# A change to a kernel

A Trainium2 kernel in Tile for eight cores. Each change is traced through the code before it is run; then its result is given, and at the end why.

## The inputs

From the reference program:

~~~python
D_MODEL = 1024
BATCH = 1
SEQ = 256
DEPTH = 2
N_BRANCHES = 4
BRANCH_WIDTH = D_MODEL // N_BRANCHES
MOBA_HEADS = 4
MOBA_HEAD_DIM = BRANCH_WIDTH // MOBA_HEADS
MOBA_BLOCK = 256
MOBA_TOPK = 3
Q_BLOCK = 128
CONV_WIDTH = 3
POOL_WINDOWS = (2, 4, 8, 16)
POOL_GROUP = BRANCH_WIDTH // len(POOL_WINDOWS)
DIFF_HEADS = 4
DIFF_V_DIM = BRANCH_WIDTH // DIFF_HEADS
DIFF_QK_DIM = DIFF_V_DIM // 2
REL_BUCKETS = 32
REL_MAX_DIST = 128
N_ATTN_HEADS = MOBA_HEADS + DIFF_HEADS
N_MIX_SLICES = 10
W_IN_WIDTH = N_MIX_SLICES * BRANCH_WIDTH + N_BRANCHES * D_MODEL
D_FF_DENSE = 2816
N_EXPERTS = 8
TOP_K_EXPERTS = 2
D_FF_EXPERT = 3584
N_DENSE = (DEPTH + 1) // 2
N_MOE = DEPTH // 2
RMS_EPS = 1e-6
SUBLN_EPS = 1e-5
NEG_INF = -1e30
kernel_name = "hybrid_moba_conv_pool_diffattn_moe"
_drawn_inputs = setup_float32
def setup_float32(seed: int = 0) -> dict:
    key = jax.random.key(0)
    ks = jax.random.split(key, 20)
    def nrm(k, shape, scale):
        return jax.random.normal(k, shape, jnp.float32) * scale
    return {
        "x": nrm(ks[0], (BATCH, SEQ, D_MODEL), 1.0),
        "bias_table": nrm(ks[1], (REL_BUCKETS, N_ATTN_HEADS), 0.5),
        "mix_norm_g": 1.0 + nrm(ks[2], (DEPTH, D_MODEL), 0.05),
        "w_in": nrm(ks[3], (DEPTH, D_MODEL, W_IN_WIDTH), D_MODEL ** -0.5),
        "conv_w": nrm(ks[4], (DEPTH, CONV_WIDTH, BRANCH_WIDTH), CONV_WIDTH ** -0.5),
        "pool_w": nrm(ks[5], (DEPTH, len(POOL_WINDOWS), POOL_GROUP, POOL_GROUP), POOL_GROUP ** -0.5),
        "pool_scale": 1.0 + nrm(ks[6], (DEPTH, BRANCH_WIDTH), 0.1),
        "diff_lambda": nrm(ks[7], (DEPTH, 4, DIFF_QK_DIM), 0.1),
        "diff_subln_g": 1.0 + nrm(ks[8], (DEPTH, DIFF_V_DIM), 0.05),
        "branch_proj": nrm(ks[9], (DEPTH, N_BRANCHES, BRANCH_WIDTH, D_MODEL), BRANCH_WIDTH ** -0.5),
        "w_out": nrm(ks[10], (DEPTH, D_MODEL, D_MODEL), D_MODEL ** -0.5),
        "ffn_norm_g": 1.0 + nrm(ks[11], (DEPTH, D_MODEL), 0.05),
        "dense_w1": nrm(ks[12], (N_DENSE, D_MODEL, D_FF_DENSE), D_MODEL ** -0.5),
        "dense_w3": nrm(ks[13], (N_DENSE, D_MODEL, D_FF_DENSE), D_MODEL ** -0.5),
        "dense_w2": nrm(ks[14], (N_DENSE, D_FF_DENSE, D_MODEL), D_FF_DENSE ** -0.5),
        "moe_router": nrm(ks[15], (N_MOE, D_MODEL, N_EXPERTS), D_MODEL ** -0.5),
        "moe_w1": nrm(ks[16], (N_MOE, N_EXPERTS, D_MODEL, D_FF_EXPERT), D_MODEL ** -0.5),
        "moe_w3": nrm(ks[17], (N_MOE, N_EXPERTS, D_MODEL, D_FF_EXPERT), D_MODEL ** -0.5),
        "moe_w2": nrm(ks[18], (N_MOE, N_EXPERTS, D_FF_EXPERT, D_MODEL), D_FF_EXPERT ** -0.5),
        "final_norm_g": 1.0 + nrm(ks[19], (D_MODEL,), 0.05),
    }
def setup_float32(seed=0):
    import zlib
    import numpy as np
    out = dict(_drawn_inputs(seed))
    spreads = {}
    factors = {}
    for name, (base, spread) in spreads.items():
        noise = np.random.default_rng([zlib.crc32(name.encode()), seed]).standard_normal(out[name].shape)
        drawn = base * np.exp(spread * noise) if base else spread * noise
        out[name] = __import__('jax').numpy.asarray(drawn.astype(out[name].dtype))
    for name, factor in factors.items():
        out[name] = (out[name] * factor).astype(out[name].dtype)
    return out
def setup_inputs():
    return {k: jnp.asarray(v).astype(jnp.bfloat16) for k, v in setup_float32(0).items()}
~~~

## The kernel

This version passes the check below. Parts that the changes do not touch are left out, as marked.

~~~python
import math
import numpy as np
import concourse.bass as bass
from concourse import mybir
AX = ("core_a", "core_b", "hbm")
BF = mybir.dt.bfloat16
HF = mybir.dt.float16
F32 = mybir.dt.float32
FR = mybir.dt.float32r
ACT = mybir.ActivationFunctionType
ALU = mybir.AluOpType
X = mybir.AxisListType.X
RG = [list(range(8))]
NT = 256
CAP = 104
EPS = 1e-6
SUBLN_EPS = 1e-5
NEG = -1e30
def input_shard_spec():
    return {
        "bias_table": (None, AX),
        "conv_w": (None, None, AX),
# ... lines 23 to 36 left out
def _bucket(d):
    n = np.maximum(d, 0)
    nf = np.maximum(n, 16).astype(np.float32)
    large = 16 + (np.log(nf / np.float32(16)) / np.float32(math.log(8.0)) * np.float32(16)).astype(np.int32)
    large = np.minimum(large, 31)
    return np.where(n < 16, n, large)
def _tables():
# ... lines 44 to 55 left out
    cst = np.zeros((8, 128, 16), np.float32)
    li = [0.8 - 0.6 * math.exp(-0.3 * l) for l in range(2)]
    for c in range(8):
# ... lines 59 to 66 left out
        cst[c, :, 4] = c
        cst[c, :, 5] = isd * (1 - li[0])
        cst[c, :, 6] = isd * (1 - li[1])
        cst[c, :, 7] = 1 - isd
        cst[c, :, 8:10] = -0.5 * isd
    a = np.arange(128)
    c128 = np.zeros((128, 3, 128), np.float32)
# ... lines 74 to 77 left out
    iota = np.broadcast_to(np.arange(1, 153, dtype=np.float32), (128, 152)).copy()
    return oh, pm, cst, c128, iota, li
def kernel(tc, ins, outs):
    import ml_dtypes
    nc = tc.nc
    V, S, T, G, SY = nc.vector, nc.scalar, nc.tensor, nc.gpsimd, nc.sync
# ... lines 84 to 92 left out
    KB = 1024
    W0 = 112 * KB
    with tc.sbuf_pool(name="wp", bufs=1) as wp, tc.sbuf_pool(name="cp", bufs=1) as cp, \
            tc.sbuf_pool(name="gp", bufs=3) as gp, tc.sbuf_pool(name="ap", bufs=1) as ap, \
            tc.sbuf_pool(name="mo", bufs=1) as mo, tc.psum_pool(name="pp", bufs=8) as pp:
        cnt = [0]
        def ps(shape, dtype=F32):
            cnt[0] += 1
            n = 1
            for q in shape[1:]:
                n *= q
            t = pp.tile([128, 2048 // mybir.dt.size(dtype)], dtype, tag="ps", name=f"ps{cnt[0]}")
            v = t[0:shape[0], 0:n]
            if len(shape) == 3:
                v = v.rearrange("p (a b) -> p a b", a=shape[1])
            return v
        def tmp(shape, dtype, tag, pool=None):
            cnt[0] += 1
            return (pool or ap).tile(shape, dtype, tag=tag, name=f"{tag}_{cnt[0]}")
        places = {}
        tops = {"early": 88 * KB, "mix": 88 * KB, "ffn": 88 * KB, "moe": 88 * KB}
        def region(phase):
            def alloc(shape, dtype, tag):
                n = mybir.dt.size(dtype)
                for q in shape[1:]:
                    n *= q
                n = (n + 31) // 32 * 32
                key = (phase, tag)
                if key not in places:
                    places[key] = tops[phase]
                    tops[phase] += n
                    assert tops[phase] <= 112 * KB, (phase, tag, tops)
                cnt[0] += 1
                return wp.tile(shape, dtype, name=f"{tag}_{cnt[0]}", offset=places[key])
            return alloc
        early, mix, ffn, moe = (region(p) for p in ("early", "mix", "ffn", "moe"))
        def after(dma, inst):
            tc.add_manual_dep(dma.ins, inst.ins.name, mybir.DependencyInfo(mybir.DependencyClass.Sync, mybir.DependencyReason.DATA), reason="pace")
        xin = early([128, 2, 1024], BF, "xin")
        xv = ins["x"][0].rearrange("(i p) d -> p i d", p=128)
        for i in range(2):
            SY.dma_start(out=xin[:, i, :], in_=xv[:, i, :])
        c128 = cp.tile([128, 3, 128], BF, name="c128")
        S.dma_start(out=c128[:], in_=c128_d[:, :].rearrange("p (a b) -> p a b", a=3))
        ident, tri, flipm = (c128[:, j, :] for j in range(3))
        prm = early([32, 128], BF, "prm")
        V.memset(prm[:], 0.0)
        S.dma_start(out=prm[0:8, :], in_=ins["mix_norm_g"][0].rearrange("(k p) -> k p", p=128))
        ohs = early([33, 512], BF, "ohs")
        G.dma_start(out=ohs[:], in_=oh_d[:, :])
        tcol = early([33, 1], BF, "tcol")
        V.memset(tcol[32:33, :], NEG)
        G.dma_start(out=tcol[0:32, :], in_=ins["bias_table"][:, :])
        prm2 = early([32, 128], BF, "prm2")
        V.memset(prm2[:], 0.0)
        G.dma_start(out=prm2[1:3, :], in_=ins["ffn_norm_g"][:, :])
        G.dma_start(out=prm2[3:4, :], in_=ins["final_norm_g"][:].rearrange("(a p) -> a p", a=1))
        G.dma_start(out=prm2[4:10, 64:96], in_=ins["conv_w"][:, :, :].rearrange("l i c -> (l i) c"))
        G.dma_start(out=prm2[10:12, 96:128], in_=ins["pool_scale"][:, :])
        G.dma_start(out=prm2[12:14, 0:64], in_=ins["diff_subln_g"][:, :])
        dl = early([128, 2, 4, 32], BF, "dl")
        G.dma_start(out=dl[:], in_=ins["diff_lambda"][:, :, :].rearrange("l a d -> (l a d)").partition_broadcast(128))
        identh = cp.tile([128, 128], HF, name="identh")
        G.tensor_copy(identh[:], ident)
        iota = cp.tile([128, 152], HF, name="iota")
        rt_b = cp.tile([128, 8], BF, name="rt_b")
        onesb = cp.tile([128, 128], BF, name="onesb")
        V.memset(onesb[:], 1.0)
        onesr = cp.tile([128, 128], FR, name="onesr")
        V.tensor_copy(onesr[:], onesb[:])
        mhalf = cp.tile([128, 2], F32, name="mhalf")
        V.memset(mhalf[:], -0.5)
        warm = cp.tile([128, 1], F32, name="warm")
        S.activation(warm[:], mhalf[:, 0:1], ACT.Exp)
        W = {}
        def w_tile(name, shape, off):
            W[name] = wp.tile(shape, BF, name=name, offset=off)
            return W[name]
        gate_on = [None]
        def ld(out, in_):
            d = SY.dma_start(out=out, in_=in_)
            if gate_on[0] is not None:
                after(d, gate_on[0])
        def mix_tiles(l, off):
            for nm, shape, n in (("wqk", [128, 8, 128], 2048), ("wvp", [128, 8, 128], 2048), ("wcv", [128, 8, 96], 1536),
                                 ("wg", [128, 4, 8, 128], 8192), ("pj", [128, 8, 128], 2048), ("wo", [128, 8, 128], 2048), ("pw", [128, 32], 64)):
                w_tile(f"{nm}{l}", shape, off)
                off += n
            return off
        def load_qkv(l):
            w = ins["w_in"][l].rearrange("(k p) n -> p k n", p=128)
            base = (pid % 4) * 64 + (pid // 4) * 1792
            for j in range(3):
                ld(W[f"wqk{l}"][:, :, 64 * j:64 * j + 64] if j < 2 else W[f"wvp{l}"][:, :, 0:64], w[:, :, bass.ds(base + 256 * j, 64)])
            ld(W[f"wvp{l}"][:, :, 64:128], w[:, :, bass.ds((pid // 2) * 64 + 1536, 64)])
        def load_cv(l):
            w = ins["w_in"][l].rearrange("(k p) n -> p k n", p=128)
            for j in range(3):
                ld(W[f"wcv{l}"][:, :, 32 * j:32 * j + 32], w[:, :, bass.ds(pid * 32 + 768 + 256 * j, 32)])
            ld(W[f"pw{l}"][0:64, :], ins["pool_w"][l, 0])
        def load_g(l, bs):
            w = ins["w_in"][l].rearrange("(k p) n -> p k n", p=128)
            for b in bs:
                ld(W[f"wg{l}"][:, b, :, :], w[:, :, bass.ds(pid * 128 + 2560 + 1024 * b, 128)])
        def load_po(l):
            bp, pj = ins["branch_proj"][l], W[f"pj{l}"]
            for b, p0, h0, nr, nh in ((0, 0, 0, 4, 4), (3, 64, 0, 4, 4), (1, 0, 4, 8, 2), (2, 0, 6, 8, 2)):
                ld(pj[p0:p0 + 16 * nr, h0:h0 + nh, :], bp[b].rearrange("(q h) n -> q h n", h=nh))
            ld(W[f"wo{l}"][:], ins["w_out"][l].rearrange("(p k) n -> p k n", p=128))
        off = mix_tiles(0, W0)
        for nm, shape, n in (("d1", [128, 8, 352], 5632), ("d3", [128, 8, 352], 5632), ("d2", [128, 3, 1024], 6144)):
            w_tile(nm, shape, off)
            off += n
        mix_tiles(1, off)
        cst = cp.tile([128, 16], F32, name="cst")
        xo_b = early([128, 2, 128], BF, "xo_b")
        PM = wp.tile([128, 2, 256], BF, name="PM", offset=W0 + 55 * KB)
        def first_small():
            SY.dma_start(out=cst[:], in_=cst_d[bass.ds(pid, 1), :, :].rearrange("a p n -> (a p) n"))
            SY.dma_start(out=PM[:], in_=pm_d[bass.ds(pid, 1), :, :].rearrange("a p (i t) -> (a p) i t", i=2))
            SY.dma_start(out=prm2[0:1, :], in_=ins["mix_norm_g"][1:2, bass.ds(pid * 128, 128)])
            SY.dma_start(out=xo_b[:], in_=xv[:, :, bass.ds(pid * 128, 128)])
        load_qkv(0)
        first_small()
# ... lines 217 to 227 left out
        def half(which, q, h):
            lst, src, o = ((mw1, s1, 0), (mw2, s2, W0), (mw3, s3, 56 * KB))[which - 1]
            if lst[q] is None:
                shape = [128, 4, 1024] if which == 2 else [128, 8, 512]
                lst[q] = wp.tile(shape, BF, name=f"mw{which}_{q}", offset=o + 8 * KB * q)
            if which == 2:
                ld(lst[q][:, 2 * h:2 * h + 2, :], src[:, 4 * q + 2 * h:4 * q + 2 * h + 2, :])
            else:
                ld(lst[q][:, 4 * h:4 * h + 4, :], src[:, 4 * h:4 * h + 4, 512 * q:512 * q + 512])
        order = [(w, q, h) for q in range(7) for w in (1, 3) for h in range(2)] + [(2, q, h) for q in range(7) for h in range(2)]
        def moe_next(n):
            for _ in range(n):
                half(*order.pop(0))
        def at(inst):
            gate_on[0] = inst
        def warm_pe(src, n):
            pd = ps([128, 256])
            for _ in range(n):
                T.matmul(pd, lhsT=identh[:], rhs=src, start=True, stop=True)
        ss = cp.tile([128, 2], F32, name="ss0")
        junk = early([128, 1024], BF, "junk")
        for i in range(2):
            S.activation(junk[:], xin[:, i, :], ACT.Square, scale=1.0 / 32, accum_out=ss[:, i:i + 1])
        px = [ps([128, 512], BF).rearrange("p (k t) -> p k t", k=2) for _ in range(4)]
        for i in range(2):
            for k in range(8):
                T.transpose(px[k // 2][:, k % 2, 128 * i:128 * i + 128], xin[:, i, 128 * k:128 * k + 128], ident)
        pt = ps([128, 8], BF)
        T.transpose(pt, prm[0:8, :], ident[0:8, 0:8])
        g0 = cp.tile([128, 8], F32, name="g0")
        V.tensor_copy(g0[:], pt)
        pb = ps([1, 512])
        T.matmul(pb, lhsT=tcol[:], rhs=ohs[:], start=True, stop=True)
        brow = early([1, 512], BF, "brow")
        V.tensor_copy(brow[:], pb)
        BT = wp.tile([128, 2, 256], BF, name="BT", offset=W0 + 54 * KB)
        bw = brow[0:1, :]
        for i in (1, 0):
            n = 128 * (i + 1)
            S.dma_start(out=BT[:, i, 0:n], in_=bass.AP(tensor=bw.tensor, offset=bw.offset + 128 - 128 * i, ap=[list(bw.ap[0]), [1, 128], [1, n]]))
        rtok = tmp([128, 2], F32, "rtok")
        V.tensor_scalar(ss[:], ss[:], EPS, None, op0=ALU.add)
        G.tensor_tensor(rtok[:], ss[:], mhalf[:], op=ALU.pow)
        XG = tmp([128, 8, 256], HF, "gath", gp)
        for k in range(8):
            if k in (2, 4, 7):
                S.activation(XG[:, k, :], px[k // 2][:, k % 2, :], ACT.Copy, scale=g0[:, k:k + 1])
            else:
                V.tensor_scalar(XG[:, k, :], px[k // 2][:, k % 2, :], g0[:, k:k + 1], None, op0=ALU.mult)
        def bcast(rtok):
            dg = tmp([128, 2, 128], FR, "dg")
            pR = ps([128, 256])
            for i in range(2):
                V.tensor_scalar(dg[:, i, :], ident, rtok[:, i:i + 1], None, op0=ALU.mult)
                T.matmul(pR[:, 128 * i:128 * i + 128], lhsT=onesr[:], rhs=dg[:, i, :], start=True, stop=True)
            R = tmp([128, 256], F32, "R")
            S.copy(out=R[:], in_=pR)
            return R
        GM1, GF0, GF1, GFIN, CW, PSC, SLN = 0, 1, 2, 3, 4, 10, 12
        par = cp.tile([128, 32], F32, name="par")
        rt = cp.tile([128, 8], F32, name="rt")
        cdg = cp.tile([128, 2, 3, 32], HF, name="cdg")
        gsub = cp.tile([128, 2], F32, name="gsub")
        ls = cp.tile([128, 4], F32, name="ls")
        le = cp.tile([128, 4], F32, name="le")
        neglam = cp.tile([128, 2], F32, name="neglam")
        lamv = cp.tile([128, 2, 2], F32, name="lamv")
        V.memset(lamv[:], 1.0)
        xT = cp.tile([128, 256], F32, name="xT")
        xgo = cp.tile([128, 256], F32, name="xgo")
        gh = cp.tile([128, 4], F32, name="gh")
        lp = early([128, 4, 32], F32, "lp")
        G.tensor_tensor(lp[:].rearrange("p (l a) d -> p l a d", l=2), dl[:, :, 0::2, :], dl[:, :, 1::2, :], op=ALU.mult)
        def params():
            pt = ps([128, 32], BF)
            T.transpose(pt, prm2[:], ident[0:32, 0:32])
            V.tensor_copy(par[:], pt)
            V.tensor_reduce(ls[:], lp[:], axis=X, op=ALU.add)
            S.activation(le[:], ls[:], ACT.Exp)
            for l in range(2):
                V.tensor_tensor(neglam[:, l:l + 1], le[:, 2 * l + 1:2 * l + 2], le[:, 2 * l:2 * l + 1], op=ALU.subtract)
                V.tensor_scalar(lamv[:, l, 1:2], neglam[:, l:l + 1], -lam_init[l], cst[:, 2:3], op0=ALU.add, op1=ALU.mult)
            for j in range(6):
                G.tensor_scalar(cdg[64:96, j // 3, j % 3, :], identh[64:96, 64:96], par[64:96, CW + j:CW + j + 1], None, op0=ALU.mult)
        def params2():
            for l in range(2):
                V.tensor_scalar(gsub[:, l:l + 1], par[:, SLN + l:SLN + l + 1], cst[:, 5 + l:6 + l], cst[:, 7:8], op0=ALU.mult, op1=ALU.add)
            V.tensor_scalar(gh[:], par[:, 0:4], 0.5, None, op0=ALU.mult)
            px = ps([128, 256], BF)
            for i in range(2):
                T.transpose(px[:, 128 * i:128 * i + 128], xo_b[:, i, :], ident)
            S.copy(out=xT[:], in_=px)
            G.tensor_scalar(xgo[:], xT[:], par[:, GF0:GF0 + 1], None, op0=ALU.mult)
            G.tensor_copy(rt[:], rt_b[:])
        def gather(src, pat="R p f -> S p R f", **kw):
            dst = tmp([128, 8, 256], HF, "gath", gp)
            how = "rearrange" if "p S f" in pat.split("->")[0] else "repeat"
            with tc.collective(replica_groups=RG, shared_outs=[dst[:]], sems=1) as cc:
                inc = cc.remote_dma_broadcast_einops(dst[:], src, remote_sem=cc.sems[0], **{how: pat}, **kw)
                cc.wait_inc(cc.sems[0], inc, acquire=[dst[:]])
            return dst
        def residual(psrc):
            V.scalar_tensor_tensor(xT[:], in0=psrc, scalar=0.5, in1=xT[:], op0=ALU.mult, op1=ALU.add)
        def scaled(out, psrc, gcol):
            return V.scalar_tensor_tensor(out, in0=psrc, scalar=gh[:, gcol:gcol + 1], in1=xgo[:], op0=ALU.mult, op1=ALU.add)
        def prescale(gcol):
            V.tensor_scalar(xgo[:], xT[:], par[:, gcol:gcol + 1], None, op0=ALU.mult)
        def norm_hop(psrc, gcol, gnext):
            xg = tmp([128, 256], HF, "xg")
            scaled(xg[:], psrc, gcol)
            residual(psrc)
            sq = tmp([128, 256], BF, "sq")
            S.activation(sq[:], xT[:], ACT.Square, scale=1.0 / 32)
            pr = ps([128, 2])
            for i in range(2):
                T.matmul(pr[:, i:i + 1], lhsT=sq[:, 128 * i:128 * i + 128], rhs=onesb[:, 0:1], start=True, stop=True)
            warm_pe(xg[:], 10)
            row = tmp([128, 2], F32, "row")
            gC = V.tensor_scalar(row[:], pr, EPS / 8, None, op0=ALU.add)
            at(gC)
            if gcol == GF0:
                load_g(1, (1, 2, 3))
                load_po(1)
                moe_next(2)
            else:
                moe_next(8)
            xgT = tmp([128, 8, 256], HF, "gath", gp)
            rows = tmp([128, 8, 2], F32, "rows")
            with tc.collective(replica_groups=RG, shared_outs=[xgT[:], rows[:]], sems=2) as cc:
# ... lines 357 to 359 left out
                cc.wait_inc(cc.sems[1], i2, acquire=[rows[:]])
            prescale(gnext)
            rsum = tmp([128, 2], F32, "rsum")
            V.tensor_reduce(rsum[:], rows[:].rearrange("p r f -> p f r"), axis=X, op=ALU.add)
            rtok = tmp([128, 2], F32, "rtok")
            G.tensor_tensor(rtok[:], rsum[:], mhalf[:], op=ALU.pow)
            return xgT, rtok
        def mixer(l, XG, R, rtok):
# ... lines 368 to 372 left out
            if R is None:
                R = bcast(rtok)
# ... lines 375 to 377 left out
            Q = mix([64, 2, 256], HF, "Q")
            K = mix([64, 256], HF, "K")
            V.tensor_tensor(K[:], pq[64:128], R[64:128, :], op=ALU.mult)
            for m in range(2):
                V.scalar_tensor_tensor(Q[:, m, :], in0=pq[0:64], scalar=cst[0:64, m:m + 1], in1=R[0:64, :], op0=ALU.mult, op1=ALU.mult)
            sc = [ps([128, 2, 128]), ps([128, 2, 256])]
            for i in (1, 0):
                for m in range(2):
                    T.matmul(sc[i][:, m, :], lhsT=flipm, rhs=BT[:, i, 0:128 * (i + 1)], start=True, stop=False)
                    T.matmul(sc[i][:, m, :], lhsT=Q[:, m, 128 * i:128 * i + 128], rhs=K[:, 0:128 * (i + 1)], start=False, stop=True)
            if l == 0:
                params()
            nm = [mix([128, 2], F32, f"nm{i}") for i in range(2)]
            sm = [mix([128, 2], F32, f"sm{i}") for i in range(2)]
            E = [mix([128, 2, 128], HF, "E0"), mix([128, 2, 256], HF, "E1")]
            for i in (1, 0):
                V.tensor_reduce(nm[i][:], sc[i], axis=X, op=ALU.max, negate=True)
                for m in range(2):
                    S.activation(E[i][:, m, :], sc[i][:, m, :], ACT.Exp, bias=nm[i][:, m:m + 1], accum_out=sm[i][:, m:m + 1])
            pv = ps([128, 2, 128])
            for i in range(2):
                for k in range(8):
                    T.matmul(pv[:, i, :], lhsT=XG[:, k, 128 * i:128 * i + 128], rhs=wvp[:, k, :], start=k == 0, stop=k == 7)
            cv = mix([96, 3, 256], F32, "cv")
            u = mix([96, 258], HF, "u")
            G.memset(u[64:96, 0:2], 0.0)
            for j in (2, 0, 1):
                V.tensor_tensor(cv[64:96, j, :], pc[32 * j:32 * j + 32], R[32 * j:32 * j + 32, :], op=ALU.mult)
            VP = mix([128, 2, 128], HF, "VP")
            G.tensor_tensor(u[64:96, 2:258], cv[64:96, 2, :], cv[64:96, 0, :], op=ALU.mult)
            th = mix([128, 4, 256], HF, "th")
            def gates(h):
                pg = ps([128, 2, 256])
                for b in range(2):
                    for k in range(8):
                        T.matmul(pg[:, b, :], lhsT=wg[:, 2 * h + b, k, :], rhs=XG[:, k, :], start=k == 0, stop=k == 7)
                return pg
            def gate_act(h, pg):
                z = mix([128, 2, 256], F32, f"z{h}")
                for b in range(2):
                    V.tensor_tensor(z[:, b, :], pg[:, b, :], R[:], op=ALU.mult)
                S.activation(th[:, 2 * h:2 * h + 2, :], z[:], ACT.Tanh, scale=0.5)
            pg0 = gates(0)
            if l == 0:
                params2()
            rs = [mix([128, 2], F32, f"rs{i}") for i in range(2)]
            dm = [mix([128, 2, 128], HF, f"dm{i}") for i in range(2)]
            pa = [ps([128, 128]), ps([128, 2, 128])]
            AT = [mix([128, 128], HF, "AT0"), mix([128, 2, 128], HF, "AT1")]
            for i in (1, 0):
                V.reciprocal(rs[i][:], sm[i][:])
                V.tensor_tensor(rs[i][:], rs[i][:], lamv[:, l, :], op=ALU.mult)
                for m in range(2):
                    V.tensor_scalar(dm[i][:, m, :], identh[:], rs[i][:, m:m + 1], None, op0=ALU.mult)
                V.tensor_scalar(VP[:, 1 - i, :], pv[:, 1 - i, :], rtok[:, 1 - i:2 - i], None, op0=ALU.mult)
            for i in (1, 0):
                for kt in range(i + 1):
                    for m in range(2):
                        T.matmul(pa[1][:, kt, :] if i else pa[0], lhsT=E[i][:, m, 128 * kt:128 * kt + 128], rhs=dm[i][:, m, :], start=m == 0, stop=m == 1)
                if i:
                    S.copy(out=AT[1][:], in_=pa[1])
                else:
                    V.tensor_copy(AT[0][:], pa[0])
            po = ps([128, 2, 64])
            T.matmul(po[:, 1, :], lhsT=AT[1][:, 0, :], rhs=VP[:, 0, 0:64], start=True, stop=False)
            T.matmul(po[:, 1, :], lhsT=AT[1][:, 1, :], rhs=VP[:, 1, 0:64], start=False, stop=True)
            T.matmul(po[:, 0, :], lhsT=AT[0][:], rhs=VP[:, 0, 0:64], start=True, stop=True)
            warm_pe(AT[1][:].rearrange("p a b -> p (a b)"), 10)
            so = mix([128, 2], F32, "so")
            jk = mix([128, 64], BF, "jk")
            for i in (1, 0):
                S.activation(jk[:], po[:, i, :], ACT.Square, scale=0.125, accum_out=so[:, i:i + 1])
            V.tensor_scalar(so[:], so[:], SUBLN_EPS, None, op0=ALU.add)
            rr = mix([128, 2], F32, "rr")
            G.tensor_tensor(rr[:], so[:], cst[:, 8:10], op=ALU.pow)
            on = mix([128, 2, 64], HF, "on")
            V.tensor_copy(on[:], po)
            pl = ps([64, 256])
            for i in range(2):
                T.matmul(pl, lhsT=VP[:, i, 64:128], rhs=PM[:, i, :], start=i == 0, stop=i == 1)
            plb = mix([64, 256], HF, "plb")
            S.copy(out=plb[:], in_=pl)
            pcv = ps([128, 256])
            for j in range(3):
                T.matmul(pcv[64:96], lhsT=cdg[64:96, l, j, :], rhs=u[64:96, j:j + 256], start=j == 0, stop=j == 2, tile_position=(64, 64))
            V.tensor_tensor(mine[64:96, :], pcv[64:96], cv[64:96, 1, :], op=ALU.mult)
            py = ps([128, 256])
            T.matmul(py[96:128], lhsT=pw[0:64, :], rhs=plb[:], start=True, stop=True, tile_position=(0, 96))
            S.activation(mine[96:128, :], py[96:128], ACT.Copy, scale=par[96:128, PSC + l:PSC + l + 1])
            dn = mix([128, 2, 128], HF, "dn")
            pn = ps([64, 256])
            for i in range(2):
                V.tensor_scalar(dn[:, i, :], identh[:], rr[:, i:i + 1], None, op0=ALU.mult)
                T.matmul(pn[:, 128 * i:128 * i + 128], lhsT=on[:, i, :], rhs=dn[:, i, :], start=True, stop=True)
            gA = V.tensor_scalar(mine[0:64, :], pn, gsub[0:64, l:l + 1], None, op0=ALU.mult)
            at(gA)
            if l == 0:
                ld(W["d2"][:, 0:2, :], ins["dense_w2"][0, 0:256].rearrange("(k p) n -> p k n", p=128))
                ld(W["d2"][0:96, 2, :], ins["dense_w2"][0, 256:352])
                load_qkv(1)
            else:
                moe_next(2)
            Y = tmp([128, 8, 256], HF, "gath", gp)
            parts = ((64, 96, 4, 6, 2), (96, 128, 6, 8, 2), (0, 64, 0, 4, 4))
            with tc.collective(replica_groups=RG, shared_outs=[Y[:]], sems=3) as cc:
                incs = [cc.remote_dma_broadcast_einops(Y[:, h0:h1, :], mine[p0:p1, :], remote_sem=sem, repeat="R (p h) f -> S (R p) h f", sizes={"h": nh})
                        for sem, (p0, p1, h0, h1, nh) in zip(cc.sems, parts)]
                for sem, inc, (_, _, h0, h1, _) in zip(cc.sems, incs, parts):
                    cc.wait_inc(sem, inc, acquire=[Y[:, h0:h1, :]])
            pg1 = gates(1)
            gate_act(0, pg0)
            gate_act(1, pg1)
            pps = [ps([128, 2, 256]) for _ in range(2)]
            for b, (p0, p1, hs) in enumerate(((0, 64, range(4)), (0, 128, (4, 5)), (0, 128, (6, 7)), (64, 128, range(4)))):
                for h in hs:
                    T.matmul(pps[b // 2][:, b % 2, :], lhsT=pj[p0:p1, h, :], rhs=Y[p0:p1, h, :], start=h == hs[0], stop=h == hs[-1], tile_position=(p0, 0))
            mm = mix([128, 4, 256], HF, "mm")
            for h in range(2):
                V.scalar_tensor_tensor(mm[:, 2 * h:2 * h + 2, :], in0=th[:, 2 * h:2 * h + 2, :], scalar=1.0, in1=pps[h], op0=ALU.add, op1=ALU.mult)
            m2 = mix([128, 2, 256], HF, "m2")
            V.tensor_tensor(m2[:], mm[:, 0:2, :], mm[:, 2:4, :], op=ALU.add)
            mg = tmp([128, 256], HF, "mg")
            gB = V.tensor_tensor(mg[:], m2[:, 0, :], m2[:, 1, :], op=ALU.add)
            at(gB)
            if l == 0:
                load_cv(1)
                load_g(1, (0,))
            else:
                moe_next(2)
            warm_pe(mg[:], 13)
            MG = gather(mg[:], pat="R (p h) f -> S (R p) h f", sizes={"h": 8})
            pw_ = ps([128, 256])
            for k in range(8):
                T.matmul(pw_, lhsT=wo[:, k, :], rhs=MG[:, k, :], start=k == 0, stop=k == 7)
            return pw_
        def scatter_evac(parts, snd, add=False):
            for h in range(4):
                d = snd[:, 2 * h:2 * h + 2, :]
                if add:
                    r = V.tensor_tensor(d, parts[h], d, op=ALU.add)
                elif h % 2:
                    r = V.tensor_copy(d, parts[h])
                else:
                    r = S.copy(out=d, in_=parts[h])
            return r
        def reduce_hop(snd):
            RV = gather(snd[:], pat="R p S f -> S p R f")
            pr = ps([128, 256])
            for k in range(8):
                T.matmul(pr, lhsT=identh[:], rhs=RV[:, k, :], start=k == 0, stop=k == 7)
            return pr
        XG, rtok = norm_hop(mixer(0, XG, None, rtok), GF0, GM1)
        gT = ffn([128, 3, 256], HF, "gT")
        R = None
        for j in range(3):
            M = 128 if j < 2 else 96
            pa = ps([128, 2, 256])
            for w, d in enumerate(("d1", "d3")):
                for k in range(8):
                    T.matmul(pa[0:M, w, :], lhsT=W[d][:, k, 128 * j:128 * j + M], rhs=XG[:, k, :], start=k == 0, stop=k == 7)
                if R is None:
                    R = bcast(rtok)
            z = ffn([128, 2, 256], F32, f"z{j}")
            for w in range(2):
                V.tensor_tensor(z[0:M, w, :], pa[0:M, w, :], R[0:M, :], op=ALU.mult)
            t = ffn([128, 256], F32, f"tf{j}")
            S.activation(t[0:M, :], z[0:M, 0, :], ACT.Tanh, scale=0.5)
            V.scalar_tensor_tensor(t[0:M, :], in0=t[0:M, :], scalar=1.0, in1=z[0:M, 0, :], op0=ALU.add, op1=ALU.mult)
            V.tensor_tensor(gT[0:M, j, :], t[0:M, :], z[0:M, 1, :], op=ALU.mult)
        parts = []
        for h in range(4):
            po = ps([128, 2, 256])
            for e in range(2):
                m = 2 * h + e
                for j in range(3):
                    M = 128 if j < 2 else 96
                    T.matmul(po[:, e, :], lhsT=W["d2"][0:M, j, 128 * m:128 * m + 128], rhs=gT[0:M, j, :], start=j == 0, stop=j == 2)
            parts.append(po)
        snd = tmp([128, 8, 256], HF, "gath", gp)
        at(scatter_evac(parts, snd))
        moe_next(1)
        warm_pe(snd[:, 7, :], 18)
        XG, rtok = norm_hop(reduce_hop(snd), GM1, GF1)
        pr = mixer(1, XG, None, rtok)
        xg = moe([128, 256], F32, "xgf")
        residual(pr)
        scaled(xg[:], pr, GF1)
        sqf = moe([128, 256], BF, "sqf")
        S.activation(sqf[:], xT[:], ACT.Square, scale=1.0 / 32)
        xgb = tmp([128, 256], HF, "xg")
        V.tensor_copy(xgb[:], xg[:])
        prescale(GFIN)
        pt = ps([128, 256], HF)
        pl = ps([128, 2, 16])
        for i in range(2):
            T.matmul(pl[:, i, 0:8], lhsT=xg[:, 128 * i:128 * i + 128], rhs=rt[:], start=True, stop=True)
            T.matmul(pl[:, i, 8:9], lhsT=sqf[:, 128 * i:128 * i + 128], rhs=onesb[:, 0:1], start=True, stop=True)
        for i in range(2):
            T.transpose(pt[:, 128 * i:128 * i + 128], xgb[:, 128 * i:128 * i + 128], identh[:])
        lg = tmp([128, 2, 9], F32, "lg")
        V.tensor_copy(lg[:], pl[:, :, 0:9])
        tm = tmp([128, 256], HF, "xg")
        at(S.copy(out=tm[:], in_=pt))
        moe_next(len(order))
        XT = tmp([128, 8, 256], HF, "gath", gp)
        LG = cp.tile([128, 8, 18], F32, name="LG")
        with tc.collective(replica_groups=RG, shared_outs=[XT[:], LG[:]], sems=2) as cc:
            i2 = cc.remote_dma_broadcast_einops(LG[:], lg[:].rearrange("p a b -> p (a b)"), remote_sem=cc.sems[1], repeat="R p f -> S p R f")
# ... lines 586 to 588 left out
        lgs = cp.tile([128, 2, 9], F32, name="lgs")
        V.tensor_reduce(lgs[:].rearrange("p a b -> p (a b)"), LG[:].rearrange("p r f -> p f r"), axis=X, op=ALU.add)
        rm = cp.tile([128, 2], F32, name="rm")
        V.tensor_scalar(rm[:], lgs[:, :, 8], EPS, None, op0=ALU.add)
        G.tensor_tensor(rm[:], rm[:], mhalf[:], op=ALU.pow)
        m8 = cp.tile([128, 2, 8], F32, name="m8")
        ix = cp.tile([128, 2, 8], mybir.dt.uint32, name="ix")
# ... lines 596 to 598 left out
        eq = cp.tile([128, 2, 2], F32, name="eq")
        V.tensor_scalar(eq[:], ix[:, :, 0:2], cst[:, 4:5], None, op0=ALU.is_equal)
        mask = cp.tile([128, 2], F32, name="mask")
        V.tensor_reduce(mask[:], eq[:], axis=X, op=ALU.add)
        maskb = cp.tile([128, 2], BF, name="maskb")
        V.tensor_copy(maskb[:], mask[:])
# ... lines 605 to 610 left out
        pos = cp.tile([128, 2], F32, name="pos")
        V.tensor_tensor(pos[:], ppos[:, 0:2], mask[:], op=ALU.mult)
        ntok = cp.tile([1, 1], mybir.dt.int32, name="ntok")
        def sel_tile(c0, n, scal, tag):
            t = tmp([128, 2, n], HF, tag)
            p = pos
            if c0:
                p = tmp([128, 2], F32, tag + "p")
                V.tensor_scalar(p[:], pos[:], -float(c0), None, op0=ALU.add)
            for i in range(2):
                V.tensor_scalar(t[:, i, :], iota[:, 0:n], p[:, i:i + 1], scal[:, i:i + 1], op0=ALU.is_equal, op1=ALU.mult)
            return t
        sel0 = sel_tile(0, CAP, rm, "sel")
        V.tensor_copy(ntok[:], ppos[0:1, 2:3])
        dd = cp.tile([128, 2], F32, name="dd")
        V.tensor_tensor(dd[:], m8[:, :, 1], m8[:, :, 0], op=ALU.subtract)
        V.tensor_tensor(dd[:], dd[:], rm[:], op=ALU.mult)
        ee = cp.tile([128, 2], F32, name="ee")
        S.activation(ee[:], dd[:], ACT.Exp)
        w12 = cp.tile([128, 2, 2], F32, name="w12")
# ... lines 631 to 634 left out
        gate = cp.tile([128, 2], F32, name="gate")
        V.tensor_reduce(gate[:], eq[:], axis=X, op=ALU.add)
        def expert_pass(c0, C, sel):
            nf = 512 // C
            HG = mo.tile([128, 8, C], HF, name=f"HG{c0}", offset=8512)
# ... lines 640 to 659 left out
            GT = mo.tile([128, 28, C], HF, name=f"GT{c0}", offset=0)
            groups = [(f, min(nf, 28 - f)) for f in range(0, 28, nf)]
            for gi, (f0, n) in enumerate(groups):
# ... lines 663 to 668 left out
                t = mo.tile([128, nf, C], HF, name=f"mt{c0}_{gi}", offset=10944)
# ... lines 670 to 673 left out
            for ci, (a, M) in enumerate(chunks):
                Ysb = mo.tile([128, 1024], HF, name=f"Ysb{c0}_{ci}", offset=8512) if ci == 0 else tmp([24, 1024], HF, "Ysb1")
# ... lines 676 to 684 left out
            for h in range(4):
                po = ps([128, 2, 256])
                for e in range(2):
                    m = 2 * h + e
                    for ci, (a, M) in enumerate(chunks):
                        T.matmul(po[:, e, :], lhsT=Ys[ci][0:M, 128 * m:128 * m + 128], rhs=selT[ci][0:M, :], start=ci == 0, stop=ci == len(chunks) - 1)
                parts.append(po)
            return parts
        snd = tmp([128, 8, 256], HF, "gath", gp)
        scatter_evac(expert_pass(0, CAP, sel0), snd)
        nreg = nc.values_load(ntok[0:1, 0:1], min_val=0, max_val=256)
        with tc.If(nreg > CAP):
            scatter_evac(expert_pass(CAP, 256 - CAP, sel_tile(CAP, 256 - CAP, rm, "selo")), snd, add=True)
        pr = reduce_hop(snd)
        xgb = tmp([128, 256], HF, "xg")
        residual(pr)
        scaled(xgb[:], pr, GFIN)
        sqf = tmp([128, 256], BF, "sq")
        S.activation(sqf[:], xT[:], ACT.Square, scale=1.0 / 32)
        pt = ps([128, 256], HF)
        pl = ps([128, 2])
        for i in range(2):
            T.transpose(pt[:, 128 * i:128 * i + 128], xgb[:, 128 * i:128 * i + 128], identh[:])
        for i in range(2):
            T.matmul(pl[:, i:i + 1], lhsT=sqf[:, 128 * i:128 * i + 128], rhs=onesb[:, 0:1], start=True, stop=True)
        tm = tmp([128, 256], HF, "xg")
        S.copy(out=tm[:], in_=pt)
        lg = tmp([128, 2], F32, "lgf")
        V.tensor_scalar(lg[:], pl, EPS / 8, None, op0=ALU.add)
        XT2 = tmp([128, 8, 256], HF, "gath", gp)
        LG2 = cp.tile([128, 8, 2], F32, name="LG2")
# ... lines 716 to 720 left out
        l2 = cp.tile([128, 2], F32, name="l2")
        V.tensor_reduce(l2[:], LG2[:].rearrange("p r f -> p f r"), axis=X, op=ALU.add)
        rf = cp.tile([128, 2], F32, name="rf")
        G.tensor_tensor(rf[:], l2[:], mhalf[:], op=ALU.pow)
        fin = mo.tile([128, 2, 8, 128], BF, name="fin", offset=0)
        x2v = XT2[:].rearrange("p r (i d) -> p i r d", i=2)
        V.tensor_scalar(fin[:, 0], x2v[:, 0], rf[:, 0:1], None, op0=ALU.mult)
        V.tensor_scalar(fin[:, 1], x2v[:, 1], rf[:, 1:2], None, op0=ALU.mult)
        for i in range(2):
            (SY if i else S).dma_start(out=out[0, 128 * i:128 * i + 128, :], in_=fin[:, i].rearrange("p r d -> p (r d)"))
~~~

## The check

Each version is built for the chip and then run in the instruction-level simulator with its race detector on. The run must end, and the outputs must be finite and agree with the reference within bounds. A version can fail by a data race, a semaphore race, a deadlock, NaN or inf, wrong values, a read of memory that it has not written, or a refusal by the build. The simulator fills memory that was never written with NaN and refuses most reads of bytes that still belong to an earlier tile. Tile gives a tile its slot at its first write; tiles of one tag take their slots in the order in which the code first writes them, while other ready work may be reordered; a deadlock over slots is found when the kernel is built.

## Change 1, to the kernel above

~~~diff
--- before.py
+++ after.py
@@ -110,7 +110,7 @@
             cnt[0] += 1
             return (pool or ap).tile(shape, dtype, tag=tag, name=f"{tag}_{cnt[0]}")
         places = {}
-        tops = {"early": 88 * KB, "mix": 88 * KB, "ffn": 88 * KB, "moe": 88 * KB}
+        tops = {"early": 88 * KB, "mix": 88 * KB, "ffn": 88 * KB, "moe": 88 * KB, "setup": 110 * KB}
         def region(phase):
             def alloc(shape, dtype, tag):
                 n = mybir.dt.size(dtype)
@@ -121,11 +121,11 @@
                 if key not in places:
                     places[key] = tops[phase]
                     tops[phase] += n
-                    assert tops[phase] <= 112 * KB, (phase, tag, tops)
+                    assert tops[phase] <= (112 if phase == "setup" else 110) * KB, (phase, tag, tops)
                 cnt[0] += 1
                 return wp.tile(shape, dtype, name=f"{tag}_{cnt[0]}", offset=places[key])
             return alloc
-        early, mix, ffn, moe = (region(p) for p in ("early", "mix", "ffn", "moe"))
+        early, mix, ffn, moe, setup = (region(p) for p in ("early", "mix", "ffn", "moe", "setup"))
         def after(dma, inst):
             tc.add_manual_dep(dma.ins, inst.ins.name, mybir.DependencyInfo(mybir.DependencyClass.Sync, mybir.DependencyReason.DATA), reason="pace")
         xin = early([128, 2, 1024], BF, "xin")
@@ -143,14 +143,14 @@
         tcol = early([33, 1], BF, "tcol")
         V.memset(tcol[32:33, :], NEG)
         G.dma_start(out=tcol[0:32, :], in_=ins["bias_table"][:, :])
-        prm2 = early([32, 128], BF, "prm2")
+        prm2 = setup([32, 128], BF, "prm2")
         V.memset(prm2[:], 0.0)
         G.dma_start(out=prm2[1:3, :], in_=ins["ffn_norm_g"][:, :])
         G.dma_start(out=prm2[3:4, :], in_=ins["final_norm_g"][:].rearrange("(a p) -> a p", a=1))
         G.dma_start(out=prm2[4:10, 64:96], in_=ins["conv_w"][:, :, :].rearrange("l i c -> (l i) c"))
         G.dma_start(out=prm2[10:12, 96:128], in_=ins["pool_scale"][:, :])
         G.dma_start(out=prm2[12:14, 0:64], in_=ins["diff_subln_g"][:, :])
-        dl = early([128, 2, 4, 32], BF, "dl")
+        dl = setup([128, 2, 4, 32], BF, "dl")
         G.dma_start(out=dl[:], in_=ins["diff_lambda"][:, :, :].rearrange("l a d -> (l a d)").partition_broadcast(128))
         identh = cp.tile([128, 128], HF, name="identh")
         G.tensor_copy(identh[:], ident)
@@ -205,7 +205,7 @@
             off += n
         mix_tiles(1, off)
         cst = cp.tile([128, 16], F32, name="cst")
-        xo_b = early([128, 2, 128], BF, "xo_b")
+        xo_b = setup([128, 2, 128], BF, "xo_b")
         PM = wp.tile([128, 2, 256], BF, name="PM", offset=W0 + 55 * KB)
         def first_small():
             SY.dma_start(out=cst[:], in_=cst_d[bass.ds(pid, 1), :, :].rearrange("a p n -> (a p) n"))
@@ -244,6 +244,8 @@
             pd = ps([128, 256])
             for _ in range(n):
                 T.matmul(pd, lhsT=identh[:], rhs=src, start=True, stop=True)
+        order_guard = tc.manual_schedule(engines={mybir.EngineType.PE, mybir.EngineType.DVE, mybir.EngineType.Activation})
+        order_guard.__enter__()
         ss = cp.tile([128, 2], F32, name="ss0")
         junk = early([128, 1024], BF, "junk")
         for i in range(2):
@@ -264,7 +266,7 @@
         bw = brow[0:1, :]
         for i in (1, 0):
             n = 128 * (i + 1)
-            S.dma_start(out=BT[:, i, 0:n], in_=bass.AP(tensor=bw.tensor, offset=bw.offset + 128 - 128 * i, ap=[list(bw.ap[0]), [1, 128], [1, n]]))
+            G.dma_start(out=BT[:, i, 0:n], in_=bass.AP(tensor=bw.tensor, offset=bw.offset + 128 - 128 * i, ap=[list(bw.ap[0]), [1, 128], [1, n]]))
         rtok = tmp([128, 2], F32, "rtok")
         V.tensor_scalar(ss[:], ss[:], EPS, None, op0=ALU.add)
         G.tensor_tensor(rtok[:], ss[:], mhalf[:], op=ALU.pow)
@@ -296,7 +298,7 @@
         xT = cp.tile([128, 256], F32, name="xT")
         xgo = cp.tile([128, 256], F32, name="xgo")
         gh = cp.tile([128, 4], F32, name="gh")
-        lp = early([128, 4, 32], F32, "lp")
+        lp = setup([128, 4, 32], F32, "lp")
         G.tensor_tensor(lp[:].rearrange("p (l a) d -> p l a d", l=2), dl[:, :, 0::2, :], dl[:, :, 1::2, :], op=ALU.mult)
         def params():
             pt = ps([128, 32], BF)
@@ -307,11 +309,11 @@
             for l in range(2):
                 V.tensor_tensor(neglam[:, l:l + 1], le[:, 2 * l + 1:2 * l + 2], le[:, 2 * l:2 * l + 1], op=ALU.subtract)
                 V.tensor_scalar(lamv[:, l, 1:2], neglam[:, l:l + 1], -lam_init[l], cst[:, 2:3], op0=ALU.add, op1=ALU.mult)
+            for l in range(2):
+                V.tensor_scalar(gsub[:, l:l + 1], par[:, SLN + l:SLN + l + 1], cst[:, 5 + l:6 + l], cst[:, 7:8], op0=ALU.mult, op1=ALU.add)
             for j in range(6):
                 G.tensor_scalar(cdg[64:96, j // 3, j % 3, :], identh[64:96, 64:96], par[64:96, CW + j:CW + j + 1], None, op0=ALU.mult)
         def params2():
-            for l in range(2):
-                V.tensor_scalar(gsub[:, l:l + 1], par[:, SLN + l:SLN + l + 1], cst[:, 5 + l:6 + l], cst[:, 7:8], op0=ALU.mult, op1=ALU.add)
             V.tensor_scalar(gh[:], par[:, 0:4], 0.5, None, op0=ALU.mult)
             px = ps([128, 256], BF)
             for i in range(2):
@@ -385,8 +387,6 @@
                 for m in range(2):
                     T.matmul(sc[i][:, m, :], lhsT=flipm, rhs=BT[:, i, 0:128 * (i + 1)], start=True, stop=False)
                     T.matmul(sc[i][:, m, :], lhsT=Q[:, m, 128 * i:128 * i + 128], rhs=K[:, 0:128 * (i + 1)], start=False, stop=True)
-            if l == 0:
-                params()
             nm = [mix([128, 2], F32, f"nm{i}") for i in range(2)]
             sm = [mix([128, 2], F32, f"sm{i}") for i in range(2)]
             E = [mix([128, 2, 128], HF, "E0"), mix([128, 2, 256], HF, "E1")]
@@ -394,6 +394,8 @@
                 V.tensor_reduce(nm[i][:], sc[i], axis=X, op=ALU.max, negate=True)
                 for m in range(2):
                     S.activation(E[i][:, m, :], sc[i][:, m, :], ACT.Exp, bias=nm[i][:, m:m + 1], accum_out=sm[i][:, m:m + 1])
+            if l == 0:
+                params()
             pv = ps([128, 2, 128])
             for i in range(2):
                 for k in range(8):
@@ -418,8 +420,6 @@
                     V.tensor_tensor(z[:, b, :], pg[:, b, :], R[:], op=ALU.mult)
                 S.activation(th[:, 2 * h:2 * h + 2, :], z[:], ACT.Tanh, scale=0.5)
             pg0 = gates(0)
-            if l == 0:
-                params2()
             rs = [mix([128, 2], F32, f"rs{i}") for i in range(2)]
             dm = [mix([128, 2, 128], HF, f"dm{i}") for i in range(2)]
             pa = [ps([128, 128]), ps([128, 2, 128])]
@@ -439,31 +439,31 @@
                 else:
                     V.tensor_copy(AT[0][:], pa[0])
             po = ps([128, 2, 64])
+            pl = ps([64, 256])
+            for i in range(2):
+                T.matmul(pl, lhsT=VP[:, i, 64:128], rhs=PM[:, i, :], start=i == 0, stop=i == 1)
             T.matmul(po[:, 1, :], lhsT=AT[1][:, 0, :], rhs=VP[:, 0, 0:64], start=True, stop=False)
             T.matmul(po[:, 1, :], lhsT=AT[1][:, 1, :], rhs=VP[:, 1, 0:64], start=False, stop=True)
             T.matmul(po[:, 0, :], lhsT=AT[0][:], rhs=VP[:, 0, 0:64], start=True, stop=True)
-            warm_pe(AT[1][:].rearrange("p a b -> p (a b)"), 10)
-            so = mix([128, 2], F32, "so")
-            jk = mix([128, 64], BF, "jk")
-            for i in (1, 0):
-                S.activation(jk[:], po[:, i, :], ACT.Square, scale=0.125, accum_out=so[:, i:i + 1])
-            V.tensor_scalar(so[:], so[:], SUBLN_EPS, None, op0=ALU.add)
-            rr = mix([128, 2], F32, "rr")
-            G.tensor_tensor(rr[:], so[:], cst[:, 8:10], op=ALU.pow)
-            on = mix([128, 2, 64], HF, "on")
-            V.tensor_copy(on[:], po)
-            pl = ps([64, 256])
-            for i in range(2):
-                T.matmul(pl, lhsT=VP[:, i, 64:128], rhs=PM[:, i, :], start=i == 0, stop=i == 1)
             plb = mix([64, 256], HF, "plb")
             S.copy(out=plb[:], in_=pl)
             pcv = ps([128, 256])
             for j in range(3):
                 T.matmul(pcv[64:96], lhsT=cdg[64:96, l, j, :], rhs=u[64:96, j:j + 256], start=j == 0, stop=j == 2, tile_position=(64, 64))
+            so = mix([128, 2], F32, "so")
+            jk = mix([128, 64], BF, "jk")
+            for i in (1, 0):
+                S.activation(jk[:], po[:, i, :], ACT.Square, scale=0.125, accum_out=so[:, i:i + 1])
+            on = mix([128, 2, 64], HF, "on")
+            V.tensor_copy(on[:], po)
             V.tensor_tensor(mine[64:96, :], pcv[64:96], cv[64:96, 1, :], op=ALU.mult)
+            V.tensor_scalar(so[:], so[:], SUBLN_EPS, None, op0=ALU.add)
+            rr = mix([128, 2], F32, "rr")
+            G.tensor_tensor(rr[:], so[:], cst[:, 8:10], op=ALU.pow)
             py = ps([128, 256])
             T.matmul(py[96:128], lhsT=pw[0:64, :], rhs=plb[:], start=True, stop=True, tile_position=(0, 96))
             S.activation(mine[96:128, :], py[96:128], ACT.Copy, scale=par[96:128, PSC + l:PSC + l + 1])
+            warm_pe(AT[1][:].rearrange("p a b -> p (a b)"), 10)
             dn = mix([128, 2, 128], HF, "dn")
             pn = ps([64, 256])
             for i in range(2):
@@ -484,6 +484,8 @@
                         for sem, (p0, p1, h0, h1, nh) in zip(cc.sems, parts)]
                 for sem, inc, (_, _, h0, h1, _) in zip(cc.sems, incs, parts):
                     cc.wait_inc(sem, inc, acquire=[Y[:, h0:h1, :]])
+            if l == 0:
+                params2()
             pg1 = gates(1)
             gate_act(0, pg0)
             gate_act(1, pg1)
@@ -566,7 +568,6 @@
         S.activation(sqf[:], xT[:], ACT.Square, scale=1.0 / 32)
         xgb = tmp([128, 256], HF, "xg")
         V.tensor_copy(xgb[:], xg[:])
-        prescale(GFIN)
         pt = ps([128, 256], HF)
         pl = ps([128, 2, 16])
         for i in range(2):
@@ -576,6 +577,7 @@
             T.transpose(pt[:, 128 * i:128 * i + 128], xgb[:, 128 * i:128 * i + 128], identh[:])
         lg = tmp([128, 2, 9], F32, "lg")
         V.tensor_copy(lg[:], pl[:, :, 0:9])
+        prescale(GFIN)
         tm = tmp([128, 256], HF, "xg")
         at(S.copy(out=tm[:], in_=pt))
         moe_next(len(order))
@@ -728,3 +730,4 @@
         V.tensor_scalar(fin[:, 1], x2v[:, 1], rf[:, 1:2], None, op0=ALU.mult)
         for i in range(2):
             (SY if i else S).dma_start(out=out[0, 128 * i:128 * i + 128, :], in_=fin[:, i].rearrange("p r d -> p (r d)"))
+        order_guard.__exit__(None, None, None)
~~~

### Trace

1. Hunks in order.
 - `tops` gains "setup" at 110 KB; the assert caps the other regions at 110 KB.
 - `prm2`, `dl`, `xo_b`, `lp` move from `early` to `setup`.
 - `order_guard` wraps everything from `ss0` to the output stores in `tc.manual_schedule` for PE, DVE and Activation.
 - The `BT` DMA moves from S to G.
 - The `gsub` writes move from `params2` to `params`.
 - `params()` moves behind the Exp loop; `params2()` moves behind the Y collective.
 - The attention tail is reordered: `pl`, `plb`, `pcv` first, then `so`, `on`, `rr`, `py`, with `warm_pe` last.
 - `prescale(GFIN)` moves behind the `lg` copy.

2. Space in `setup`. `prm2` is 128·2 = 256 B, `dl` 2·4·32·2 = 512 B, `xo_b` 512 B, `lp` 4·32·4 = 512 B. The total is 1792 of 2048 B, ending below 112 KB = `W0`, where the weight tiles begin.

3. Space in `mix`, now 22528 B, in bytes: Q 1024, K 512, nm 64, sm 64, E0 512, E1 1024, cv 3072, u 516 rounded to 544, VP 512, th 2048, z0 and z1 4096, rs 64, dm 1024, AT0 256, AT1 512, plb 512, so 32, jk 128, on 256, rr 32, dn 512, mm 2048, m2 1024. The sum is 19872. `mine` is allocated in a left-out line; if it is a `mix` tile, at [128, 256] HF it would add 512, giving 20384. About 2 KiB would then remain. Other left-out allocations are not guessed at.

4. Space elsewhere. `ffn`: 1536 + 6144 + 3072 = 10752. `early`: 4096 + 256 + 1024 + 32 + 2048 + 1024 = 8480. `moe` prints 1536. All stay under 22528.

5. Which bytes do the new places share? `mw3_q` lies at 56 KB + 8 KB·q, so `mw3_6` covers 104–112 KB and overlaps `setup`. The printed `moe_next` calls before the final one take 2 + 1 + 8 + 2 + 2 = 15 halves. Index 14 is (3, 3, 0), which is `mw3_3` at 80–88 KB. So `mw3_6` is loaded only by `moe_next(len(order))`, after layer 1. The last setup reads stand in layer 0 (`params`, `params2`), and the load must wait for those tiles' release.

6. Does a fixed order deadlock over overlapped offsets? In the old layout `xo_b` lay at offsets 6176–6688 from 88 KB and `cv` at 3200–6272 or a little later. `cv` is written before `params2` reads `xo_b`, so with DVE and PE in code order `cv` would wait on a transpose placed behind it. After the change `xo_b` is at 110 KB, outside `mix`. The same holds for `prm2` (read in `params`), `dl` and `lp`.

7. Remaining `early` tiles: `xin` is last read by the transposes, `prm` by `T.transpose(pt, prm[0:8, :], ...)`, `tcol` and `ohs` by the `pb` matmul, and `junk` is only written by the Squares. All stand before the mixer. `brow` is last read by the `BT` DMAs on G, which need only the DVE copy of `pb`. A mix tile over `brow` waits for a DMA that needs nothing from a later instruction. No cycle.

8. PSUM slots: 8, one tag; tiles live in code order. Setup: four `px`, then `pt` and `pb`, at most 6. Scores: `sc` 2, plus `pq` and `pc` from left-out lines, 4; `params` `pt` now comes after the `sc` reads. Gates: `pv` and `pg0`. Attention: `pg0`, `pa` 2, then `po`, `pl`, `pcv`, at most 6 even with nothing of `pa` released. Tail: `pg0`, `py`, `pd`, `pn`. After the hop: `pg0` and the `px` of `params2`; then `pg0`, `pg1`, two `pps`, 4. FFN and the expert end hold four `po`. The inner tiles of `expert_pass` are in left-out lines.

9. Does `pl`, created after `po` but written first, upset the slots? A slot is taken at first write: `pl`, then `po`. `pl` needs only VP and `PM`; `po` needs AT, which precedes both. No cycle.

10. SBUF tags. `gath` has 3 slots: XG, Y and MG fill them in layer 0. The next tile `xgT` needs XG released; XG's last reader is `gates(1)`, before MG's matmuls. `xg` has 1 slot: `tm` needs `xgb` free, and the transposes of `xgb` precede `S.copy(out=tm[:], in_=pt)`. `rtok` is last read by the VP scaling, before the next `norm_hop`.

11. Moved writers. `lamv[:, l, 1:2]` is written in `params` and first read in `V.tensor_tensor(rs[i][:], rs[i][:], lamv...)`, later. `cdg` from `params` is read at `pcv`. `par` at PSC is read at `mine[96:128]`. `gsub` is now written in `params`, after `V.tensor_copy(par[:], pt)`, and read at `gA`; its `cst` columns come from `first_small`.

12. Does anything read `xT`, `xgo`, `gh` or `rt` before the later `params2`? The first `scaled` and `residual` come in `norm_hop(mixer(0, ...))`, after the mixer returns. `rt` is read in the router. The printed mixer body between the two places uses none of them. Closed by `scaled(xg[:], psrc, gcol)` being the first use.

13. Tail reorder. `so` is written by two Squares, then by the `SUBLN_EPS` add, then read by the G pow into `rr`; `dn` reads `rr` afterwards. `plb` is copied before `py`. `on` is copied from `po` before `pn`. `AT[1]` exists before `warm_pe`. The three writes to `mine` keep disjoint partitions, and the send follows them in the code.

14. `prescale(GFIN)` writes `xgo` from `xT`. `scaled(xg[:], pr, GF1)` read the old `xgo` earlier, and `residual(pr)` precedes. The next read of `xgo` is the final `scaled(xgb[:], pr, GFIN)`. The value is unchanged.

15. `BT` on G: is the DMA legal there? Source and destination are BF in SBUF, with no cast and no transpose. The Trainium skill's DMA page says plain DMAs may be issued from GpSimd as SWDGE and names a descriptor limit from the SBUF carveout; 128 rows per DMA is small. DVE 2-port modes can delay descriptor generation but only for the length of an instruction. The DVE copy producing `brow` is a dependency Tile tracks.

16. Gated loads: each `after(d, inst)` points at an instruction earlier in code than the readers of the load (`gA` of layer 0 before the layer-1 weights, `gB` before `wcv1`). SY is outside the fixed order, so PE waits only on loads gated by earlier code.

17. The guard spans `tc.collective` and `tc.If`. How the builder treats these under `manual_schedule` is not shown. The guard is closed inside the pools, after the last store.

18. Weighing: no printed line gives a cycle, an overrun or a moved read ahead of its writer. The riskiest access is the late read of `xo_b` in `params2` under fixed order, with `mix` written in between; `xo_b = setup([128, 2, 128], BF, "xo_b")` closes it. The forecast is a pass, with residual doubt over left-out lines and the guard around the If.

Verdict before the run: it passes the check (chance of passing: 77 in 100).

### Result

The version passed the check.

## Why change 1 passed

A near version deadlocked:

~~~text
concourse.bass_interp.DeadlockException: Deadlock detected!
Tile u_38_345 (needed by I-346, InstMemset from kernel.py::405) is waiting for a slot of tag 'offset=96384 bytes=544 bufs=1 align_bytes=32' of pool 'wp' (bufs=1); live tiles on the bytes of that tag's free slots: xo_b_7_166.
Tile cv_37_344 (needed by I-347, InstTensorTensor from kernel.py::407) is waiting for a slot of tag 'offset=93312 bytes=3072 bufs=1 align_bytes=32' of pool 'wp' (bufs=1); live tiles on the bytes of that tag's free slots: xo_b_7_166.
If tiles on the same bytes must be live at the same time, give one of them other bytes, for example with offset= or a larger ring window.
[cut]
~~~

From that version to this one (the hunks that bear on the fault; 3 others are left out):

~~~diff
--- before.py
+++ after.py
@@ -111,5 +111,5 @@
             return (pool or ap).tile(shape, dtype, tag=tag, name=f"{tag}_{cnt[0]}")
         places = {}
-        tops = {"early": 88 * KB, "mix": 88 * KB, "ffn": 88 * KB, "moe": 88 * KB}
+        tops = {"early": 88 * KB, "mix": 88 * KB, "ffn": 88 * KB, "moe": 88 * KB, "setup": 110 * KB}
         def region(phase):
             def alloc(shape, dtype, tag):
@@ -122,9 +122,9 @@
                     places[key] = tops[phase]
                     tops[phase] += n
-                    assert tops[phase] <= 112 * KB, (phase, tag, tops)
+                    assert tops[phase] <= (112 if phase == "setup" else 110) * KB, (phase, tag, tops)
                 cnt[0] += 1
                 return wp.tile(shape, dtype, name=f"{tag}_{cnt[0]}", offset=places[key])
             return alloc
-        early, mix, ffn, moe = (region(p) for p in ("early", "mix", "ffn", "moe"))
+        early, mix, ffn, moe, setup = (region(p) for p in ("early", "mix", "ffn", "moe", "setup"))
         def after(dma, inst):
             tc.add_manual_dep(dma.ins, inst.ins.name, mybir.DependencyInfo(mybir.DependencyClass.Sync, mybir.DependencyReason.DATA), reason="pace")
@@ -206,5 +206,5 @@
         mix_tiles(1, off)
         cst = cp.tile([128, 16], F32, name="cst")
-        xo_b = early([128, 2, 128], BF, "xo_b")
+        xo_b = setup([128, 2, 128], BF, "xo_b")
         PM = wp.tile([128, 2, 256], BF, name="PM", offset=W0 + 55 * KB)
         def first_small():
~~~

The version holds because every tile read late in layer 0 now lies outside the bytes that `mix` reuses. The easiest place to break is `xo_b`. This change moves `params2()` behind the Y collective, and `order_guard` holds PE, DVE and Activation to code order. So the transposes of `xo_b[:, i, :]` stand behind the mixer's writes to `cv`. `xo_b = setup([128, 2, 128], BF, "xo_b")` keeps it right, together with `"setup": 110 * KB` and the assert that caps the other regions at 110 KB.

The near version kept `xo_b` in `early`, at bytes 6176–6688 above 88 KB. `cv` there is `offset=93312 bytes=3072`, or 3200–6272, and `u` is `offset=96384 bytes=544`, or 6272–6816. Both overlap `xo_b`, and the message names both as waiting with `xo_b_7_166` live. The last readers of `xo_b` are PE transposes. In PE's fixed order they stand behind the `pcv` matmuls, which read `u`, and `u` is filled from `cv`. So `cv` and `u` wait for `xo_b` to be released, its release waits for the transposes, and these wait behind `pcv`: the slot can never free.

The rule comes from the message: tiles on the same bytes cannot be live together. The base kernel has the same overlap, but no fixed order; the transposes could likely run ahead of `cv`. On the chip: not run.

The trace in hindsight. The forecast was right. Step 6 decided it: it found the overlap of `xo_b` with `cv`, and the move that ends it. Its "or a little later" closes at exactly 3200, since the message puts `cv` at 93312. It leaves out `u`, which the message also names. Step 6 also leaves out the link that closes the cycle, the `pcv` matmuls' read of `u`. Step 15 misplaces one source: the descriptor limit from the SBUF carveout is stated on the Trainium skill's page on debugging hangs, not on its DMA page. Recounted sums: `setup` 1792, `mix` 19872, `ffn` 10752, `early` 8480, `moe` 1536; 15 halves before the last load, index 14 being (3, 3, 0). Step 3 guessed at `mine` and steps 8 and 17 rested on left-out lines or builder behaviour; the pass settles these for the check: space fits, PSUM slots suffice, and the guard spans `tc.If` without refusal.

To carry over. When a change fixes engine order or delays a reader, list each tile still live then and compare its bytes with the tiles first written earlier in that order at shared `offset=` places.
